# A change to a kernel

A Trainium2 kernel in raw Bass. Each change is traced through the code before it is run; then its result is given, and at the end why.

## The inputs

From the reference program:

~~~python
D_MODEL = 1024
BATCH = 1
SEQ = 512
DEPTH = 2
CHUNK = 64
Q_BLOCK = 128
N_MIXERS = 2
N_MLA_LAYERS = (DEPTH + 1) // 2
N_GDN_LAYERS = DEPTH // 2
MLA_HEADS = D_MODEL // 128
MLA_NOPE = 128
MLA_ROPE = 64
MLA_V = 128
MLA_Q_LORA = 3 * D_MODEL // 8
MLA_KV_LORA = D_MODEL // 4
ROPE_THETA = 10000.0
GDN_HEADS = D_MODEL // 128
GDN_DK = 128
GDN_DV = 128
GDN_CONV = 4
D_FF = 4 * D_MODEL
NORM_EPS = 1e-6
MAX_POS_OFFSET = 65536
kernel_name = 'hybrid_mla_gdn_sandwich_adaln'
~~~

The reference program's inputs, by name, type and shape:

~~~text
x: float32 [1, 512, 1024]
c: float32 [1, 1024]
positions: int32 [1, 512]
ada_w: float32 [2, 1024, 6144]
ada_b: float32 [2, 6144]
sandwich_g: float32 [2, 4, 1024]
mla_w_in: float32 [1, 1024, 704]
mla_q_norm_g: float32 [1, 384]
mla_kv_norm_g: float32 [1, 256]
mla_w_uq: float32 [1, 384, 1536]
mla_w_ukv: float32 [1, 256, 2048]
mla_w_o: float32 [1, 1024, 1024]
gdn_w_in: float32 [1, 1024, 4112]
gdn_conv_w: float32 [1, 4, 3072]
gdn_a_log: float32 [1, 8]
gdn_dt_bias: float32 [1, 8]
gdn_out_norm_g: float32 [1, 128]
gdn_w_o: float32 [1, 1024, 1024]
ffn_w1: float32 [2, 1024, 4096]
ffn_w2: float32 [2, 4096, 1024]
~~~

## The kernel

This version passes the check below. Parts that the changes do not touch are left out, as marked.

~~~python
from contextlib import ExitStack
import numpy as np
import concourse.bass as bass
from concourse import mybir
F32 = mybir.dt.float32
F32R = mybir.dt.float32r
I32 = mybir.dt.int32
ALU = mybir.AluOpType
ACT = mybir.ActivationFunctionType
AX = mybir.AxisListType
P = 128
D = 1024
# ... lines 13 to 64 left out
def build(nc, a, out):
# ... lines 66 to 70 left out
    with root:
# ... lines 72 to 872 left out
                                for k in range(KD):
                                    if t == 8:
                                        pe.wait_ge(u_rest, u0 + k + 1 + 8 * g)
                                    last = product(pe, ps, hi[:, k, P * i:P * i + P], lo[:, k, P * i:P * i + P],
                                                   m_hi[:, k], m_lo[:, k], k == 0, k == KD - 1)
                                last.then_inc(tile_done, 1)
                                if i == 0 and has_ada(j - 1, final):
                                    ada_reduce(pe, ADA_MLP + j - 1, g)
                            if j == 7 and has_ada(7, final):
                                ada_reduce(pe, ADA_MLP + 7, g)
                    groups(pe, body)
                @block.gpsimd
                def _(pool):
                    edge_pool(pool, edge, usq)
                    for i in range(2):
                        pool.memset(y[:, 4 * i:4 * i + 4], 0.0).then_inc(y_added, 1)
                    add_squares(pool, "edge_y", edge + 1, (sq[1],))
                @block.scalar
                def _(act):
                    edge_act(act, edge, (l, 3), usq, relu, f_hi, n0 + 1)
                    def body(g, final):
                        for j in range(8):
                            for i in range(2 if j < 4 else 0):
                                t = 2 * j + i
                                act.wait_ge(tile_done, t0 + t + 1 + 16 * g)
                                if t >= 2:
                                    act.wait_ge(u_rest, u0 + t - 1 + 8 * g)
                                act.activation(relu[t % 2][:], bank[t % 4][:], ACT.Relu).then_inc(relu_done, 1)
                                act.wait_ge(relu_done, u0 + t + 1 + 8 * g)
                                act.activation(u_hi[:, t], relu[t % 2][:], ACT.Square).then_inc(u_rounded, 1)
                            for t in range(2 * j - 8, 2 * j - 6) if final and j >= 4 else ():
                                act.wait_ge(y_added, y0 + 2 + 24 + t + 1)
                                square_y(act, edge + 1, t, y[:, t])
                            if not final or (j < 7 and n0 + 24 + j + 2 < N_END):
                                round_weights(act, n0 + j + 2, g)
                    groups(act, body)
                @block.vector
                def _(dve):
                    edge_dve(dve, edge, (l, 2), (l, 3), usq, relu, f_hi, f_lo, n0 + 1)
                    def body(g, final):
                        for j in range(8):
                            if has_ada(j, final):
                                ada_multiply(dve, ADA_MLP + j, g)
                            if j < 4:
                                for i in range(2):
                                    t = 2 * j + i
                                    dve.wait_ge(relu_done, u0 + t + 1 + 8 * g)
                                    dve.tensor_tensor(usq[t % 2][:], relu[t % 2][:], relu[t % 2][:],
                                                      ALU.mult).then_inc(u_squared, 1)
                                    dve.wait_ge(u_squared, u0 + t + 1 + 8 * g)
                                    dve.wait_ge(u_rounded, u0 + t + 1 + 8 * g)
                                    dve.tensor_tensor(u_lo[:, t], usq[t % 2][:], u_hi[:, t].bitcast(F32),
                                                      ALU.subtract).then_inc(u_rest, 1)
                                    if j and i == 0 and has_ada(j - 1, final):
                                        ada_finish(dve, ADA_MLP + j - 1, g)
                            else:
                                for i in range(2):
                                    t = 2 * j + i
                                    dve.wait_ge(tile_done, t0 + t + 1 + 16 * g)
                                    dve.wait_ge(y_added, y0 + t - 6 + 8 * g)
                                    dve.tensor_tensor(y[:, t - 8], y[:, t - 8], bank[4 + t % 2][:],
                                                      ALU.add).then_inc(y_added, 1)
                                    if i == 0 and has_ada(j - 1, final):
                                        ada_finish(dve, ADA_MLP + j - 1, g)
                            if j == 7 and has_ada(7, final):
                                ada_finish(dve, ADA_MLP + 7, g)
                            if not final or (j < 7 and n0 + 24 + j + 2 < N_END):
                                rest_weights(dve, n0 + j + 2, g)
                    groups(dve, body)
            u_stack.close()
        PAIRS = HEADS // 2
        pre_copied, z_done, conv_step, conv_silu = sem("pre_copied"), sem("z_done"), sem("conv_step"), sem("conv_silu")
        hn_squared, hn_summed, hn_root, hn_inv, hn_spread, hn_scaled = (
            sem("hn_" + v) for v in ("squared", "summed", "root", "inv", "spread", "scaled"))
        names = ("gram", "turned", "kv_used", "diff", "grow_exp", "decay_exp", "core_dve", "off", "w_ready",
                 "w_copied", "step_ready", "stepped", "uw_ready", "uw_copied")
        (gram, turned_kv, kv_used, diff, grow_exp, decay_exp, core_dve, off, w_ready, w_copied, step_ready,
         stepped, uw_ready, uw_copied) = (sem("core_" + v) for v in names)
        scan_ws, scan_new, scan_kv, scan_state = (sem("scan_" + v) for v in ("ws", "new", "kv", "state"))
        on_squared, on_summed, on_root, on_inv, on_spread, on_step, on_hi = (
            sem("on_" + v) for v in ("squared", "summed", "root", "inv", "spread", "step", "hi"))
        N_CH = SEQ // CHUNK
        FILL_FRONT = ((0, 4), (4, 8), (8, 12), (12, 16))
        FILL_W = ((16, 18), (18, 21), (24, 27), (30, 33), (36, 39), (42, 45))
        FILL_STEP = ((18, 18), (21, 24), (27, 30), (33, 36), (39, 42), (45, 48))
        def flat(v):
            return v.rearrange("p t c -> p (t c)")
        def over_tiles(v):
            return v.unsqueeze(1).to_broadcast([P, TT, P])
        def token_scalar(v, h):
            return v[:, :, h:h + 1].to_broadcast([P, TT, P])
        def tiles4(v):
            return v.rearrange("p (t c) -> p t c", t=TT)
        def halves(v, l, which):
            m = 1 << l
            return v.rearrange("p (b two m) -> p b two m", two=2, m=m)[:, :, which, :]
        def packed(v, l):
            return v.rearrange("p (b m) -> p b m", m=1 << l)
        def first_chunk(q):
            return N_GDN + 4 * q
        def proj_bank(q, t):
            return bank[t % 4] if q == 0 else bank[7 - t % 2]
        def stat_bank(q, j):
            return bank[4 + j] if q == 0 else bank[j]
        def hn_sum_cols(q):
            return bank[4][:, 0:4 * TT] if q == 0 else bank[6][:, 0:4 * TT]
        def project(pe, q, steps, h_hi, h_lo):
            for s in steps:
                t, k = s // KD, s % KD
                if k == 0:
                    pe.wait_ge(w_lo_ready, first_chunk(q) + t // 2 + 1)
                    ahead = 4 if q == 0 else 2
                    if q and t == 7:
                        pe.wait_ge(hn_root, 2 * q + 2)
                    if t >= ahead:
                        pe.wait_ge(pre_copied, 6 * q + t - ahead + 1)
                    elif q and t == 1:
                        pe.wait_ge(core_dve, 8 * (q - 1) + 3)
                hi, lo = w_views(first_chunk(q) + t // 2, KD)
                cols = slice(P * (t % 2), P * (t % 2) + P)
                last = product(pe, proj_bank(q, t)[:], hi[:, k, cols], lo[:, k, cols], h_hi[:, k], h_lo[:, k],
                               k == 0, k == KD - 1)
                if k == KD - 1:
                    last.then_inc(tile_done, 1)
        def copy_pre(act, q, t, pre):
            act.wait_ge(tile_done, tiles_to[first_chunk(q)] + t + 1)
            act.wait_ge(conv_step, 2 + 24 * q + (4 * (t - 1) if t >= 2 else 0))
            act.activation(pre[t % 2][:, CONV - 1:], proj_bank(q, t)[:], ACT.Copy).then_inc(pre_copied, 1)
        def silu_conv(act, q, t, dst):
            act.wait_ge(conv_step, 2 + 24 * q + 4 * t + 4)
            act.activation(dst[t], dst[t], ACT.Silu).then_inc(conv_silu, 1)
        def silu_z(act, q, i, z_t):
            act.wait_ge(tile_done, tiles_to[first_chunk(q)] + 6 + i + 1)
            act.activation(z_t[:, i], proj_bank(q, 6 + i)[:], ACT.Silu).then_inc(z_done, 1)
        def convolve(dve, q, t, pre, dst):
            dve.wait_ge(pre_copied, 6 * q + t + 1)
            for j in range(CONV):
                at = V_CONV + 24 * j + 8 * (t // 2) + 2 * q + t % 2
                tap, w = pre[t % 2][:, j:j + SEQ], vec[:, at:at + 1]
                if j == 0:
                    dve.tensor_scalar(dst[t], tap, w, None, ALU.mult).then_inc(conv_step, 1)
                else:
                    dve.wait_ge(conv_step, 2 + 24 * q + 4 * t + j)
                    dve.scalar_tensor_tensor(dst[t], tap, w, dst[t], ALU.mult, ALU.add).then_inc(conv_step, 1)
        def square_head(act, q, j, dst):
            act.wait_ge(conv_silu, 6 * q + 6)
            if j >= 2:
                act.wait_ge(hn_summed, 4 * q + j - 1)
            act.activation(sq[j % 2][:], dst[j], ACT.Square).then_inc(hn_squared, 1)
        def sum_head(pe, q, j):
            pe.wait_ge(hn_squared, 4 * q + j + 1)
            for t in range(TT):
                last = pe.matmul(hn_sum_cols(q)[:, TT * j + t:TT * j + t + 1], sq[j % 2][:, P * t:P * t + P],
                                 ones[:, 0:1], start=True, stop=True)
            last.then_inc(hn_summed, 1)
        def root_heads(act, q, hn_tok):
            act.wait_ge(hn_summed, 4 * q + 4)
            sums = hn_sum_cols(q)
            act.activation(hn_tok[:, 0:2 * TT], sums[:, 0:2 * TT], ACT.Sqrt, bias=bias_t[:, 1:2],
                           scale=float(P)).then_inc(hn_root, 1)
            act.activation(hn_tok[:, 2 * TT:], sums[:, 2 * TT:], ACT.Sqrt, bias=bias_t[:, 0:1]).then_inc(hn_root, 1)
        def invert_heads(dve, q, hn_tok):
            dve.wait_ge(hn_root, 2 * q + 2)
            dve.reciprocal(hn_tok[:], hn_tok[:]).then_inc(hn_inv, 1)
        def spread_heads(pe, q, hn_tok):
            pe.wait_ge(hn_inv, q + 1)
            for j in range(4):
                for t in range(TT):
# ... lines 1041 to 1048 left out
        def gdn_pair(pair, h_hi, h_lo, g_, g_cum, beta, beta_eg, to_end, end_decay, state, v_new, sets, pre, hn_tok, core):
            q = pair + 1
            more = q < PAIRS
# ... lines 1052 to 1062 left out
            with nc.Block() as block:
                @block.sync
                def _(sp):
                    for n in range(n_next, n_next + 3) if more else ():
                        load_weights(sp, n + 2, src_of(n + 2))
                @block.tensor
                def _(pe):
# ... lines 1070 to 1078 left out
                    def fill(a, b):
                        if more:
                            project(pe, q, range(a, b), h_hi, h_lo)
# ... lines 1082 to 1091 left out
                    fill(*FILL_FRONT[0])
# ... lines 1093 to 1098 left out
                    fill(*FILL_FRONT[1])
                    pe.wait_ge(core_dve, 8 * pair + 4)
                    turn(bank[2], v_t[:, 0])
                    fill(*FILL_FRONT[2])
# ... lines 1103 to 1106 left out
                    fill(*FILL_FRONT[3])
                    for l in range(LEVELS):
# ... lines 1109 to 1116 left out
                        fill(*FILL_W[l])
# ... lines 1118 to 1127 left out
                        fill(*FILL_STEP[l])
# ... lines 1129 to 1148 left out
                def _(act):
# ... lines 1150 to 1153 left out
                    if more:
# ... lines 1155 to 1162 left out
                    for l in range(LEVELS):
                        if l:
                            copy_w(l)
                        for what, v in after[l] if more else ():
                            if what == "pre":
                                copy_pre(act, q, v, pre)
                            elif what == "silu":
                                silu_conv(act, q, v, dst)
                            else:
                                round_weights(act, n_next + v)
                    for i in range(2):
                        act.wait_ge(uw_ready, 2 * pair + i + 1)
                        act.activation(flat(u_tok[:, i]), bank[i][:], ACT.Copy).then_inc(uw_copied, 1)
                        act.activation(flat(w_t[:, i]), bank[2 + i][:], ACT.Copy).then_inc(uw_copied, 1)
                    if more:
                        silu_conv(act, q, 5, dst)
                @block.vector
                def _(dve):
                    for i, h in enumerate(heads):
                        dve.wait_ge(gram, 4 * pair + (1, 3)[i])
                        for t in range(TT):
                            dve.tensor_scalar(decay[:, i, t], bank[4 + i][:, P * t:P * t + P], g_cum[:, t, h:h + 1], 0.0,
                                              ALU.subtract, ALU.min).then_inc(diff, 1)
                    for i in range(2):
                        at = 8 * pair + 4 * i
                        dve.wait_ge(decay_exp, 2 * pair + i + 1)
                        dve.tensor_tensor(decay[:, i], decay[:, i], over_tiles(const[:, C_TRI:C_TRI + P]),
                                          ALU.mult).then_inc(core_dve, 1)
                        dve.wait_ge(core_dve, at + 1)
                        dve.tensor_tensor(flat(l_t[:, i]), flat(decay[:, i]), bank[i][:], ALU.mult).then_inc(core_dve, 1)
                        dve.wait_ge(core_dve, at + 2)
                        dve.wait_ge(gram, 4 * pair + (2, 4)[i])
                        beta_row = bank[(6, 4)[i]]
                        dve.tensor_tensor(flat(l_t[:, i]), flat(l_t[:, i]), beta_row[:], ALU.mult).then_inc(core_dve, 1)
                        dve.tensor_tensor(flat(a_qk[:, i]), flat(decay[:, i]), bank[2 + i][:], ALU.mult).then_inc(core_dve, 1)
                    for i, h in enumerate(heads):
                        dve.tensor_tensor(q_t[:, i], flat(grow[:, i]), q_t[:, i], ALU.mult).then_inc(kv_used, 1)
                        dve.wait_ge(turned_kv, 4 * pair + 2 * i + 1)
                        for dst_, f in ((kbg, beta_eg), (k_end, to_end)):
                            dve.tensor_tensor(dst_[:, i], tiles4(bank[5 - i][:]), token_scalar(f, h), ALU.mult).then_inc(kv_used, 1)
                        dve.wait_ge(turned_kv, 4 * pair + 2 * i + 2)
                        dve.tensor_tensor(v_beta[:, i], tiles4(bank[2 + i][:]), token_scalar(beta, h), ALU.mult).then_inc(kv_used, 1)
                    if more:
                        rest_weights(dve, n_next + 1)
                    dve.wait_ge(kv_used, 8 * pair + 8)
                    after = {0: (("conv", 0), ("rest", 2)), 1: (("conv", 1),), 2: (("conv", 2),), 3: (("conv", 3), ("rest", 3)),
                             4: (("conv", 4),), 5: (("conv", 5),)}
                    for l in range(LEVELS):
                        for i in range(2):
                            if l == 0:
                                dve.wait_ge(w_ready, 12 * pair + i + 1)
                                dve.tensor_tensor(inv[:, i], over_tiles(ident), tiles4(bank[i][:]), ALU.subtract).then_inc(stepped, 1)
                                dve.tensor_tensor(inv_t[:, i], over_tiles(ident), l_off[:, i], ALU.subtract).then_inc(stepped, 1)
                            else:
                                dve.wait_ge(step_ready, 10 * pair + 2 * (l - 1) + i + 1)
                                if l < LEVELS - 1:
                                    part = halves(flat(inv[:, i]), l, 0)
                                    dve.tensor_tensor(part, part, packed(bank[2 + i][:, 0:SEQ // 2], l), ALU.subtract).then_inc(stepped, 1)
                                part = halves(flat(inv_t[:, i]), l, 1)
                                dve.tensor_tensor(part, part, packed(bank[4 + i][:, 0:SEQ // 2], l), ALU.subtract).then_inc(stepped, 1)
                        for what, v in after[l] if more else ():
                            if what == "conv":
                                convolve(dve, q, v, pre, dst)
                            else:
                                rest_weights(dve, n_next + v)
            o_n, o_f = (inv, inv_t)
            on_sums = bank[0][:, 0:2 * TT]
            with nc.Block() as block:
                @block.sync
                def _(sp):
                    if more:
                        load_weights(sp, n_next + 5, src_of(n_next + 5))
                @block.tensor
                def _(pe):
                    def fill(a, b):
                        if more:
                            project(pe, q, range(a, b), h_hi, h_lo)
                    for n in range(N_CH):
                        t, r = n // 2, CHUNK * (n % 2)
                        cols = slice(CHUNK * n, CHUNK * n + CHUNK)
                        for i in range(2):
                            pe.wait_ge(scan_state, (2 * N_CH + 1) * pair + (2 * n + i if n else 1))
                            pe.matmul(bank[i][r:r + CHUNK, 0:P], flat(w_t[:, i])[:, cols], state[:, i], start=True,
                                      stop=True).then_inc(scan_ws, 1)
                            pe.matmul(bank[4 + i][:, cols], state[:, i], q_t[:, i, cols], start=True, stop=False)
                        fill(48 + 2 * n, 50 + 2 * n)
                        for i in range(2):
                            pe.wait_ge(scan_new, 2 * (N_CH * pair + n) + i + 1)
                            vn = v_new[r:r + CHUNK, i]
# ... lines 1252 to 1259 stand in the diff
                        for t in range(TT):
                            last = pe.matmul(on_sums[:, TT * i + t:TT * i + t + 1], sq[i][:, P * t:P * t + P], ones[:, 0:1],
                                             start=True, stop=True)
                    last.then_inc(on_summed, 1)
                    fill(64, 64)
                    pe.wait_ge(on_inv, pair + 1)
                    if more:
                        pe.wait_ge(scan_state, (2 * N_CH + 1) * (pair + 1))
                        spread_heads(pe, q, hn_tok)
                        pe.wait_ge(z_done, 2 * q + 2)
                    for i in range(2):
                        for t in range(TT):
                            last = pe.matmul(bank[6 + i][:, P * t:P * t + P],
                                             rms_tok[:, TT * i + t:TT * i + t + 1].to_broadcast([P, P]), ident,
                                             start=True, stop=True)
                        last.then_inc(on_spread, 1)
                @block.vector
                def _(dve):
                    dve.memset(state[:], 0.0).then_inc(scan_state, 1)
                    for n in range(N_CH):
                        t, r = n // 2, CHUNK * (n % 2)
                        for i in range(2):
                            dve.wait_ge(scan_ws, 2 * (N_CH * pair + n) + i + 1)
                            dve.tensor_tensor(v_new[r:r + CHUNK, i], u_tok[r:r + CHUNK, i, t], bank[i][r:r + CHUNK, 0:P],
                                              ALU.subtract).then_inc(scan_new, 1)
                        for i, h in enumerate(heads):
                            dve.wait_ge(scan_kv, 2 * (N_CH * pair + n) + i + 1)
                            dve.scalar_tensor_tensor(state[:, i], state[:, i], end_decay[:, n % 2, t, h:h + 1],
                                                     bank[2 + i][:, 0:P], ALU.mult, ALU.add).then_inc(scan_state, 1)
                    if more:
                        invert_heads(dve, q, hn_tok)
                    for i in range(2):
                        dve.wait_ge(on_squared, 2 * pair + i + 1)
                        dve.scalar_tensor_tensor(flat(o_n[:, i]), bank[4 + i][:], vec[:, V_ON:V_ON + 1], z_t[:, i],
                                                 ALU.mult, ALU.mult).then_inc(on_step, 1)
                    dve.wait_ge(on_root, pair + 1)
                    dve.reciprocal(rms_tok[:], rms_tok[:]).then_inc(on_inv, 1)
                    if more:
                        rest_weights(dve, n_next + 4)
                        scale_heads(dve, q, dst)
                    dve.wait_ge(on_step, 4 * pair + 2)
                    for i in range(2):
                        dve.wait_ge(on_spread, 2 * pair + i + 1)
                        dve.tensor_tensor(flat(o_f[:, i]), flat(o_n[:, i]), bank[6 + i][:], ALU.mult).then_inc(on_step, 1)
                    for i, h in enumerate(heads):
                        dve.wait_ge(on_hi, 2 * pair + i + 1)
                        dve.tensor_tensor(o_lo[:, h], flat(o_f[:, i]), o_hi[:, h].bitcast(F32), ALU.subtract)
                @block.scalar
                def _(act):
                    if more:
                        for j in range(4):
                            square_head(act, q, j, dst)
                        root_heads(act, q, hn_tok)
                        round_weights(act, n_next + 4)
                        silu_z(act, q, 0, z_next)
                    for i in range(2):
                        act.wait_ge(scan_kv, 2 * N_CH * (pair + 1) - 1 + i)
                        act.activation(sq[i][:], bank[4 + i][:], ACT.Square).then_inc(on_squared, 1)
                    act.wait_ge(on_summed, pair + 1)
                    act.activation(rms_tok[:], on_sums, ACT.Sqrt, bias=bias_t[:, 0:1], scale=1 / P).then_inc(on_root, 1)
                    if more:
                        silu_z(act, q, 1, z_next)
                    for i, h in enumerate(heads):
                        act.wait_ge(on_step, 4 * pair + 3 + i)
                        act.activation(o_hi[:, h], flat(o_f[:, i]), ACT.Copy).then_inc(on_hi, 1)
        def gdn(h_hi, h_lo):
            st = ExitStack()
            g_, beta, g_cum = (sb(st, v, [P, TT, HEADS]) for v in ("g_", "beta", "g_cum"))
            beta_eg = sb(st, "beta_eg", [P, TT, HEADS])
            to_end = sb(st, "to_end", [P, TT, HEADS])
            end_decay = sb(st, "end_decay", [P, 2, TT, HEADS])
            state = sb(st, "state", [P, 2, P])
            v_new = sb(st, "v_new", [P, 2, P])
            hn_tok = sb(st, "hn_tok", [P, 4 * TT])
            sets = (y, sb(st, "qkvz_odd", [P, KD, SEQ]))
            pre = [sb(st, f"pre{i}", [P, CONV - 1 + SEQ]) for i in range(2)]
            temp = ExitStack()
            hf, xr = ([sb(temp, f"{v}{i}_gdn", [P, SEQ]) for i in range(2)] for v in ("hf", "xr"))
            t_, abs_, e_, u_, ln_ = (sb(temp, f"gate_temp{i}", [P, TT, HEADS]) for i in range(5))
            ba = sb(temp, "ba", [P, TT, 2 * HEADS])
            ba_f = sb(temp, "ba_f", [2 * HEADS, SEQ])
            w_ba = sb(temp, "w_ba", [P, KD, 2 * HEADS])
            w_ba_hi = sb(temp, "w_ba_hi", [P, KD, 2 * HEADS], F32R)
            w_ba_lo = sb(temp, "w_ba_lo", [P, KD, 2 * HEADS], F32R)
            head_in = sb(temp, "head_in", [P, 2, HEADS])
            def per_token(v):
                return v.rearrange("p t h -> p (t h)")
            dst, z_first, n0 = [y[:, i] for i in range(6)], y[:, 6:8], first_chunk(0)
            gate_in, gate_step, gate_act, gate_pe = sem("gate_in"), sem("gate_step"), sem("gate_act"), sem("gate_pe")
            with nc.Block() as block:
# ... lines 1350 to 1444 left out
                def _(pe):
# ... lines 1446 to 1472 left out
                    for j in range(4):
                        sum_head(pe, 0, j)
# ... lines 1475 to 1556 left out
~~~

## The check

Each version is built for the chip and then run in the instruction-level simulator with its race detector on. The run must end, and the outputs must be finite and agree with the reference within bounds. A version can fail by a data race, a semaphore race, a deadlock, NaN or inf, wrong values, a read of memory that it has not written, or a refusal by the build. The simulator fills memory that was never written with NaN and refuses most reads of bytes that still belong to an earlier tile.

## Change 1, to the kernel above

~~~diff
--- before.py
+++ after.py
@@ -1252,8 +1252,8 @@
                             pe.matmul(bank[4 + i][:, cols], vn, a_qk[r:r + CHUNK, i, t, r:r + CHUNK], start=False, stop=True)
                             pe.matmul(bank[2 + i][:, 0:P], k_end[r:r + CHUNK, i, t], vn, start=True,
                                       stop=True).then_inc(scan_kv, 1)
-                        if more and n < 4:
-                            sum_head(pe, q, n)
+                        if more and n >= 4:
+                            sum_head(pe, q, n - 4)
                     fill(64, 64)
                     for i in range(2):
                         pe.wait_ge(on_squared, 2 * pair + i + 1)
~~~

### Trace

1. The diff has one hunk, in the tensor-engine body of the second block of `gdn_pair`. The guard `more and n < 4` with `sum_head(pe, q, n)` becomes `more and n >= 4` with `sum_head(pe, q, n - 4)`. It touches `sq[j % 2]`, `hn_sum_cols(q)` (bank 6, columns 0:16 for q ≥ 1), the wait on `hn_squared` and the increment of `hn_summed`. Operands and shapes stay the same; only the trips change.

2. Indices: j still takes 0, 1, 2, 3, now on trips n = 4, 5, 6, 7. `N_CH = SEQ // CHUNK` = 8, so all four calls still happen and `hn_summed` still grows by 4 per pair. The count over the block is unchanged.

3. Position within a trip: the order on the tensor queue is the two `scan_ws` matmuls, then `fill(48 + 2 * n, 50 + 2 * n)`, then the `scan_new` matmuls, then `sum_head`. The fill of a trip therefore precedes that trip's `sum_head`.

4. Fill by hand, with KD = 1024 / 128 = 8 (48 steps finish six tiles, matching `FILL_STEP` ending at 48). n = 0: steps 48, 49, t = 6, k = 0, 1, into `proj_bank(q, 6)` = bank 7. n = 3: steps 54, 55, t = 6, k = 6, 7, closing tile 6. n = 4: steps 56, 57, t = 7, k = 0, 1, into bank 7 − 1 = 6. n = 7: steps 62, 63, closing tile 7. Tile 7 shares bank 6 with the head sums.

5. At step 56, k == 0, so `project` runs `if q and t == 7: pe.wait_ge(hn_root, 2 * q + 2)`. This is the guard that keeps tile 7 from overwriting the sums in bank 6 before ScalarE has read them. In the version before the change, all four `sum_head` calls came at n = 0..3, ahead of this wait. After it, none does.

6. Question: can `hn_root` reach 2q + 2 without those calls? For pair 0, q = 1 and `more` holds, since `PAIRS` is HEADS // 2 and GDN_HEADS = 8 gives 4. The wait is for 4. `root_heads` increments `hn_root` twice per q; the call for q = 0 accounts for 2. The two further increments come from `root_heads(act, 1, hn_tok)`, which begins with `act.wait_ge(hn_summed, 4 * q + 4)`, that is 8.

7. `hn_summed` on entry: the printed loop `sum_head(pe, 0, j)` for j in range(4) brings it to 4. Values 5 to 8 come from `sum_head(pe, 1, 0..3)`, the first of which now stands at n = 4 after `fill(56, 58)`. The tensor queue cannot get there, because its sequencer is held at the wait of step 5. The Trainium skill's PSUM page says matmuls start and complete in program order, and its tensor-engine page allows only weight loads to be pulled ahead, so no later `sum_head` matmul slips past.

8. The ScalarE side: `square_head` for j = 0 and 1 has no `hn_summed` wait and writes `sq[0]`, `sq[1]`. For j = 2 it waits `hn_summed >= 4 * 1 + 2 - 1` = 5. ScalarE stops there with the value at 4, before `root_heads`. So the cycle is: tensor engine waits for `hn_root` 4, ScalarE waits for `hn_summed` 5, and that increment lies behind the tensor engine's wait.

9. Could another engine break the cycle? VectorE proceeds through trips n = 0..3 and then, at n = 4, can use the `scan_ws` of that trip. Its `scan_new` increments release nothing on the `hn_` semaphores. Later it waits for `scan_kv` of trip 4, which sits after the blocked fill, so it stalls too. The sync engine only loads weights. None increments `hn_root` or `hn_summed` in this block.

10. Other places: `sq` reuse for j = 2, 3 remains guarded by `hn_summed`, and the later `Square` into `sq[i]` follows `root_heads` on ScalarE. Bank 6 would hold sums and tile 7 partials together if the wait were absent, but execution does not reach that overlap. Before the stall, trips 0..3 only lose matmuls into bank 6, so no new access occurs there.

11. Forecast: the first pair with `more` true stops at step 56 on every schedule, with the tensor engine and ScalarE waiting on each other. No new memory access precedes the stall, so deadlock is the first fault met.

Verdict before the run: it deadlocks (chance of passing: 2 in 100).

### Result

The version deadlocked.

~~~text
DeadlockException: Deadlock detected!
simulate(): machine quiescent with 18 timeline(s) still parked — deadlock:
  core 0 I-7062: parked on SemWait { wait: SyncWait { sync_type: semaphore, id: 175, ant_name: Some("hn_root"), wait_mode: sem_ge_imm, wait_value: Some(4), wait_reg: None }, receive_overhead_ns: 12 }
  core 0 I-7227: parked on SemWait { wait: SyncWait { sync_type: semaphore, id: 195, ant_name: Some("scan_kv"), wait_mode: sem_ge_imm, wait_value: Some(9), wait_reg: None }, receive_overhead_ns: 7 }
  core 0 I-7289: parked on SemWait { wait: SyncWait { sync_type: semaphore, id: 174, ant_name: Some("hn_summed"), wait_mode: sem_ge_imm, wait_value: Some(5), wait_reg: None }, receive_overhead_ns: 8 }
[cut]
~~~

## Trying a fix

Step 8 found this cycle: `hn_root` stuck below 4 is step 5's wait, `hn_summed` below 5 ScalarE's; `scan_kv` below 9 follows, as step 9 expected. Tile 7 must start after all four sums; postponing it keeps the moved `sum_head` calls and the bank 6 guard.

~~~diff
--- before.py
+++ after.py
@@ -1246,5 +1246,6 @@
                                       stop=True).then_inc(scan_ws, 1)
                             pe.matmul(bank[4 + i][:, cols], state[:, i], q_t[:, i, cols], start=True, stop=False)
-                        fill(48 + 2 * n, 50 + 2 * n)
+                        if n < 4:
+                            fill(48 + 2 * n, 50 + 2 * n)
                         for i in range(2):
                             pe.wait_ge(scan_new, 2 * (N_CH * pair + n) + i + 1)
@@ -1255,5 +1256,5 @@
                         if more and n >= 4:
                             sum_head(pe, q, n - 4)
-                    fill(64, 64)
+                    fill(56, 64)
                     for i in range(2):
                         pe.wait_ge(on_squared, 2 * pair + i + 1)
~~~

Tile 6 still fills on trips 0 to 3, and steps 56 to 63 run after `sum_head` 3, so ScalarE can reach `root_heads` and release `hn_root`. The step total stays 16 and `tile_done` keeps its order. Tile 7 ends before the tensor engine waits for `on_squared`, and `silu_z` for it comes later. The risk is an assumption about weight slots in left-out `round_weights`; its printed position makes a new cycle unlikely. Chance of passing: 92 in 100.

The patched version passed the check.

The patched version passed, so on this check the cycle is gone and the left-out `round_weights` lines, on which the forecast only guessed, closed no new one; it was not run on a chip. The patch cures the fault and keeps the moved `sum_head` calls and the `hn_root` wait. It gives up the interleaving of tile 7's matmuls with trips 4 to 7. The two hunks were tested only together.

## Why change 1 failed

The deciding rule comes from the code: an increment must not follow, on its queue, a wait that depends on it, directly or through another engine. The same `hn_root` wait stands in the first kernel, where the four `sum_head` calls ran at n = 0 to 3, before step 56. A chip would hang too, since the Trainium skill's hang page names unsatisfiable semaphore waits as a cause.

The trace in hindsight. The forecast was right. Steps 5 to 8 decided it: two of the waits computed there, `hn_root` 4 and `hn_summed` 5, are among those on which the run stopped, and step 9's VectorE stall at trip 4 agrees with the message too. Step 6 rests partly on left-out lines: the `root_heads` call for q = 0 is not printed, so its two increments are taken from the counting scheme. The pass of the patched version, which keeps the moved calls and only issues tile 7 after them, bears out that their order against the `hn_root` wait was the fault.

To carry over. When a producer call is moved later on its queue, find the waits on the same queue that it now follows, and check whether any of them needs, directly or through another engine, the increment just moved behind it.
